# A change to a kernel

A Trainium2 kernel in raw Bass. Each change is traced through the code before it is run; then its result is given, and at the end why.

## The inputs

From the reference program:

~~~python
D_MODEL = 1024
BATCH = 1
SEQ = 1024
DEPTH = 1
DEC_BATCH = 8
DEC_SEQ = 4
PAST_LEN = 4096
PAGE_SIZE = 128
MIX_ATTN = D_MODEL // 2
N_HEADS = 8
HEAD_DIM = MIX_ATTN // N_HEADS
N_KV_HEADS = 2
GROUP = N_HEADS // N_KV_HEADS
CONV_CH = D_MODEL - MIX_ATTN
CONV_W = 31
CMP_BLOCK = 32
CMP_STRIDE = 16
CMP_HID = 2 * HEAD_DIM
SLC_BLOCK = 64
TOP_K = 16
WINDOW = 512
Q_BLOCK = 128
D_FF = 4 * D_MODEL
PLE_DIM = 256
Q_COLS = N_HEADS * HEAD_DIM
KV_COLS = 2 * N_KV_HEADS * HEAD_DIM
GATE_COLS = 3 * N_HEADS
CONV_COLS = 2 * CONV_CH
N_IN = Q_COLS + 3 * KV_COLS + GATE_COLS + CONV_COLS
EPS = 1e-6
NEG = -1e30
FORCE_BONUS = 1e4
kernel_name = "nsa_conformer_parallel_heads_step"
F32 = jnp.float32
~~~

The reference program's inputs, by name, type and shape:

~~~text
x_prompt: float32 [1, 1024, 1024]
x_sample: float32 [8, 4, 1024]
p_prompt: float32 [1, 1, 1024, 256]
p_sample: float32 [1, 8, 4, 256]
cache_cmp_kv: float32 [1, 320, 128, 2, 2, 64]
cache_slc_kv: float32 [1, 320, 128, 2, 2, 64]
cache_win_kv: float32 [1, 8, 512, 2, 2, 64]
state_conv: float32 [1, 8, 30, 512]
page_table: int32 [8, 32]
g_attn: float32 [1, 1024]
w_in: float32 [1, 1024, 2328]
w_cmp1: float32 [1, 2, 32, 64, 128]
w_cmp2: float32 [1, 2, 128, 64]
pe_cmp: float32 [1, 2, 32, 64]
conv_w: float32 [1, 31, 512]
conv_b: float32 [1, 512]
ln_conv_g: float32 [1, 512]
ln_conv_b: float32 [1, 512]
w_out: float32 [1, 1024, 1024]
g_mlp: float32 [1, 1024]
w_up: float32 [1, 1024, 4096]
w_down: float32 [1, 4096, 1024]
g_ple: float32 [1, 1024]
w_ple: float32 [1, 256, 1024]
w_ple_gate: float32 [1, 1024, 1024]
g_final: float32 [1024]
~~~

## The kernel

This version passes the check below. Parts that the changes do not touch are left out, as marked.

~~~python
from contextlib import ExitStack
import concourse.bass as bass
from concourse import mybir
ALU = mybir.AluOpType
ACT = mybir.ActivationFunctionType
AX_X = mybir.AxisListType.X
F32 = mybir.dt.float32
F32R = mybir.dt.float32r
I32 = mybir.dt.int32
ds = bass.ds
P = 128
D = 1024
KT = D // P
T = 1024
QB = T // P
B, NEW = 8, 4
SR = B * NEW
R = T + SR
NCH = 3
CH = R // NCH
PAST, PAGE = 4096, 128
NPG = PAST // PAGE
N_POOL = 320
H, KVH, G, DH = 8, 2, 4, 64
PAIRS = H // KVH
KVC = 2 * KVH * DH
C, CW = 512, 31
CT = C // P
# ... lines 29 to 35 left out
FF = 4 * D
# ... lines 37 to 43 left out
def after(eng, sem, n):
    if isinstance(n, int) and n <= 0:
        return
    eng.wait_ge(sem, n)
# ... lines 48 to 59 left out
    def sem(self, name):
        s = self.nc.alloc_semaphore(name=name)
        self.sems.append(s)
        return s
# ... lines 64 to 90 left out
        c.ident = keep("ident", [P, P])
# ... lines 92 to 95 left out
        c.conv_v = keep("conv_v", [P, 3, CT])
# ... lines 97 to 104 left out
        c.QB = keep("QB", [P, B, 32])
# ... lines 106 to 114 left out
class Weights:
    def __init__(self, c, name, off, raw_slots=1, nk=KT, split_off=None):
        self.c, self.nk, self.raw_slots = c, nk, raw_slots
        self.raw = [c.at(f"{name}_raw{s}", [P, nk, P], F32, off + 512 * nk * s) for s in range(raw_slots)]
        o = off + 512 * nk * raw_slots if split_off is None else split_off
        self.hi = [c.at(f"{name}_hi{s}", [P, nk, P], F32R, o + 512 * nk * s) for s in range(2)]
        o += 1024 * nk
        self.lo = [c.at(f"{name}_lo{s}", [P, nk, P], F32R, o + 512 * nk * s) for s in range(2)]
        self.loaded = [c.sem(f"{name}_loaded{s}") for s in range(raw_slots)]
        self.hi_ready = c.sem(f"{name}_hi_ready")
        self.lo_ready = c.sem(f"{name}_lo_ready")
        self.done = c.sem(f"{name}_gemm_done")
        self.free = c.sem(f"{name}_psum_free")
    def load(self, sp, t, s, parts):
        rs = s % self.raw_slots
        after(sp, self.lo_ready, t - self.raw_slots + 1)
        for index, src in parts:
            sp.dma_start(self.raw[rs][index], src).then_inc(self.loaded[rs], 16)
    def split_hi(self, act, t, s, n_parts, nk=None):
# ... lines 134 to 138 left out
        self.c.nc.scalar.activation(self.hi[s][:, 0:nk, :], self.raw[rs][:, 0:nk, :], ACT.Copy).then_inc(self.hi_ready, 1)
    def split_lo(self, pool, t, s, nk=None):
        nk = nk or self.nk
        after(pool, self.hi_ready, t + 1)
        self.c.nc.gpsimd.tensor_tensor(self.lo[s][:, 0:nk, :], self.raw[s % self.raw_slots][:, 0:nk, :],
                                       self.hi[s][:, 0:nk, :].bitcast(F32), ALU.subtract).then_inc(self.lo_ready, 1)
    def multiply(self, pe, t, s, ps, xhi, xlo, nk=None, before=None):
# ... lines 146 to 156 left out
        mm.then_inc(self.done, 1)
# ... lines 158 to 163 left out
A_OFF = AREA + 64000
W1_OFF = A_OFF + 2 * 33792
WRAW_OFF = W1_OFF + 16 * K1
REST_OFF = WRAW_OFF + 4096
LATE_OFF = AREA + 149504
VW, VS, VC, KC, KS, KW = range(4, 10)
TILES = [("b", 0), ("a", 0), ("kv", KC), ("b", 1), ("a", 1), ("kv", VC), ("b", 2), ("a", 2), ("kv", VS), ("b", 3), ("a", 3), ("kv", VW),
         ("kv", KS), ("kv", KW), ("q", 0), ("q", 1), ("q", 2), ("q", 3), ("gate", 0)]
KV_COLUMNS = {KC: 0, VC: 1, KS: 2, VS: 3, KW: 4, VW: 5}
NT = len(TILES)
NR = QB + 1
# ... lines 175 to 177 left out
IN_TILE = {1: ("xT6", "xT7"), 2: ("xT8", "xT2"), 3: ("xT3", "xT4"), 4: ("xT5",), 6: ("state",), 12: ("conv",),
           14: ("rows0", "rows1", "rows2"), 15: ("rows3", "rows4", "rows5"), 16: ("rows6", "rows7", "rows8")}
NQD = NPG // 8
UNITS = [(None, 0), (None, 1)] + [(b, ch) for b in range(B) for ch in range(4)]
# ... lines 182 to 187 stand in the diff
    b = UNITS[u][0]
    return [0, 0] if b is None else [1 + NQD * b + q for q in range(NQD)]
def head_of(u, k):
    b, ch = UNITS[u]
    return 2 * ch + k if b is None else ch
def turns_before(u):
    return 2 * min(u, 2) + NQD * max(0, u - 2)
def n_rows(r):
    return P if r < QB else SR
def sent(r):
    return (3 if r >= QB // 2 else 2) if r < QB else 2 + B
def sent_from(slot, upto):
    return 16 * sum(sent(r) for r in range(slot, upto + 1, 2))
def front(c):
# ... lines 202 to 232 left out
    peT = c.at("peT", [P, 32], F32, REST_OFF + 1024)
# ... lines 234 to 237 left out
    w1hi = [c.at("w1hi0", [P, 16, P], F32R, W1_OFF), c.at("w1hi1", [P, 16, P], F32R, A_OFF + 33792 + 16 * K1)]
    w1lo = [c.at("w1lo0", [P, 16, P], F32R, W1_OFF + 8 * K1), c.at("w1lo1", [P, 16, P], F32R, A_OFF + 33792 + 24 * K1)]
    w1raw = [c.at("w1raw0", [P, 16, P], F32, W1_OFF + 8 * K1), c.at("w1raw1", [P, 16, P], F32, A_OFF + 33792 + 24 * K1)]
    raw_at = (proj_at(VW), proj_at(VW) + 8 * K1, U_OFF, U_OFF + 8 * K1)
    relaid_at = (A_OFF + 33792, A_OFF + 33792 + 8 * K1, PROJ_OFF, PROJ_OFF + 8 * K1)
    raw = [c.at(f"raw{s}", [P, 4, 8 * DH], F32, raw_at[s]) for s in range(4)]
    relaid = [c.at(f"relaid{s}", [P, 4, 8 * DH], F32, relaid_at[s]) for s in range(4)]
    NC = 16 * NPG // 2
    Xhi = [c.at(f"Xhi{s}", [P, 8, NC + 2], F32R, A_OFF + 8256 * s) for s in range(2)]
    Xlo = [c.at(f"Xlo{s}", [P, 8, NC + 2], F32R, A_OFF + 8256 * (2 + s)) for s in range(2)]
    hid = c.at("hid", [P, 2, NC], F32, WRAW_OFF)
    c.q = c.at("q_back", [P, PAIRS, R], F32, U_OFF)
    W = Weights(c, "win", WRAW_OFF, split_off=KCS_OFF)
# ... lines 251 to 257 left out
    loaded, made, masked, const_turned = c.sem("small_loaded"), c.sem("const_made"), c.sem("const_masked"), c.sem("const_turned")
# ... lines 259 to 263 left out
    read = [c.sem("bank_a_read"), c.sem("bank_b_read")]
    x_hi = c.sem("x_hi_ready")
    x_sent = [c.sem(f"x_sent{s}") for s in range(4)]
    free = [c.sem("bank0_free"), c.sem("bank1_free")]
    conv_step = c.sem("conv_step")
    u_zero, s_new, s_made, s_added = c.sem("u_zeroed"), c.sem("sampled_u_ready"), c.sem("sampled_tap_made"), c.sem("sampled_tap_added")
    crow_sent, v_kept = c.sem("crow_sent"), c.sem("v_rows_kept")
# ... lines 271 to 277 stand in the diff
    mm_done, gelu_done, l2_done, l2_kept = c.sem("layer1_done"), c.sem("gelu_done"), c.sem("layer2_done"), c.sem("layer2_kept")
    ln_added, ln_summed, ln_centred, ln_sq, ln_var, ln_stat, ln_scaled, ln_done = (c.sem("ln_added"), c.sem("ln_summed"), c.sem("ln_centred"), c.sem("ln_squared"), c.sem("ln_var"),
                                                                       c.sem("ln_stat"), c.sem("ln_scaled"), c.sem("ln_done"))
    ln_half = c.sem("ln_half_added")
    kv_out = (("prompt_cmp", "sample_cmp"), ("prompt_slc", "sample_slc"), ("prompt_win", "sample_win"))
    conv_taps = CT * CW
    cs_pages = a["cache_cmp_kv"].rearrange("o n (q e) c h d -> (o n) q (e c h d)", e=2)
    cp_pages = a["prompt_cmp"].rearrange("o b (n q e) c h d -> (o b n) q (e c h d)", e=2, q=DH)
    with (nc.psum_tensor("ps_p0", [P, NCH, 512], F32) as ps0, nc.psum_tensor("ps_p1", [P, NCH, 512], F32) as ps1,
# ... lines 287 to 289 left out
        ps_x, ps_h, ps_o = (ps1[:, 0, :], ps1[:, 1, :]), (ps1[:, 2, :], ps0[:, 0, :]), (ps0[:, 1, :], ps0[:, 2, :])
        def u_ready(eng, r):
            t = TILES.index(("a", r))
            eng.wait_ge(free[t % 2], t // 2 + 1)
        def both_read(eng, name):
            for half in range(2):
                eng.wait_ge(read[half], aux(name) + 1)
# ... lines 297 to 304 stand in the diff
                eng.wait_ge(s_added, CW)
                eng.wait_ge(turned[1], aux("conv") + 1)
            elif g >= 4:
                eng.wait_ge(relaid_ready, g - 3)
            if g == 0:
                pages = [cp_pages[n:n + 1] for n in range(4 * part, 4 * part + 4)]
            else:
                b, q = (g - 1) // NQD, (g - 1) % NQD
                _, at = nc.values_load_multi_w_load_instructions(
                    c.pages[0:1, ds(b * NPG + (8 * q + 4 * part), 4)], engines=[engine_type], min_val=0, max_val=N_POOL - 1)
                pages = [cs_pages[ds(page, 1)] for page in at]
            for n, page in enumerate(pages):
                half, i = n % 2, 2 * part + n // 2
                eng.dma_start(raw[s][DH * half:DH * half + DH, i, :], page.rearrange("o q f -> (o q) f")).then_inc(raw_loaded[part][s], 16)
        @block.sync
        def _(sp):
            def rows(r):
                src = a["x_prompt"][0, P * r:P * r + P, :] if r < QB else a["x_sample"].rearrange("b t f -> (b t) f")
                sp.dma_start(x_rows[r][0:n_rows(r), :], src).then_inc(x_loaded[r], 16)
            def weights(t):
                kind, n = TILES[t]
                if kind == "q":
                    parts = [((slice(0, P), slice(0, KT), slice(DH * e, DH * e + DH)), w_in[:, :, DH * n + e * G * DH:DH * n + e * G * DH + DH]) for e in range(2)]
                else:
                    col = {"b": COL_CONV + C + P * n, "a": COL_CONV + P * n, "kv": COL_KV + P * KV_COLUMNS.get(n, 0), "gate": COL_GATE}[kind]
                    parts = [((slice(0, P), slice(h, h + 4)), w_in[:, h:h + 4, col:col + P]) for h in (0, 4)]
                W.load(sp, t, t % 2, parts)
            def store_rows(r):
                both_read(sp, f"rows{r}")
                for e, (name_p, name_s) in enumerate(kv_out):
                    src = rowbuf[r % 2][:, KVC * e:KVC * e + KVC]
                    if r < QB:
                        r0 = P * r - (WIN if e == 2 else 0)
                        if r0 >= 0:
                            sp.dma_start(a[name_p][0, 0, r0:r0 + P].rearrange("t c h d -> t (c h d)"), src).then_inc(rows_sent[r % 2], 16)
                    elif e < 2:
                        sp.dma_start(a[name_s][0].rearrange("b t c h d -> (b t) (c h d)"), src[0:SR, :]).then_inc(rows_sent[r % 2], 16)
                    else:
                        for b in range(B):
                            sp.dma_start(a[name_s][0, b, WIN - NEW:WIN].rearrange("t c h d -> t (c h d)"),
                                         src[NEW * b:NEW * b + NEW, :]).then_inc(rows_sent[r % 2], 16)
# ... lines 346 to 358 left out
            weights(16)
            for r in range(3):
                store_rows(r)
            weights(17)
# ... lines 363 to 373 stand in the diff
            load_quad(sp, mybir.EngineType.SP, 0, 2)
            load_quad(sp, mybir.EngineType.SP, 0, 3)
            sp.wait_ge(free[0], 10)
            for e in range(3):
# ... lines 378 to 382 left out
            for g in range(4, 1 + NQD * B):
                load_quad(sp, mybir.EngineType.SP, 0, g)
            sp.wait_ge(relaid_ready, NQD * B)
# ... lines 386 to 390 left out
        def _(pool):
            nc.gpsimd.memset(c.ident[:], 0.0).then_inc(made, 1)
# ... lines 393 to 401 left out
            nc.gpsimd.iota(t_i[0:DH, 12:16], pattern=[[1, PAIRS]], base=127 + 1 - 3, channel_multiplier=0).then_inc(made, 1)
            pool.wait_ge(made, 8)
            nc.gpsimd.iota(t_i[DH:P, 12:16], pattern=[[1, PAIRS]], base=127 + 5 - 3, channel_multiplier=0).then_inc(made, 1)
            pool.wait_ge(made, 9)
            nc.gpsimd.memset(u[:, :, 0:HIST], 0.0).then_inc(u_zero, 1)
            nc.gpsimd.memset(c.QB[:], 0.0).then_inc(zeroed, 1)
# ... lines 408 to 416 left out
            def tap(k):
                if k == 0:
                    pool.wait_ge(s_new, CT)
                    both_read(pool, "state")
                    pool.wait_ge(masked, 10)
# ... lines 422 to 426 left out
                other = y_s if k else c.conv_v[:, 0, :].rearrange("p (k o t) -> p k o t", o=1, t=1).to_broadcast(shape)
                nc.gpsimd.tensor_tensor(y_s, s_prod[k % 2][:], other, ALU.add).then_inc(s_added, 1)
            def rows_v(r):
                both_read(pool, f"rows{r}")
                out = c.V[:, r, :, :] if r < QB else c.Vn[0:SR, :, :]
                nc.gpsimd.tensor_copy(out, rowbuf[r % 2][0:n_rows(r), 256:768].rearrange("p (e f) -> p e f", e=2)[:, :, P:2 * P]).then_inc(v_kept, 1)
            for r in range(CT):
                new_u(r)
            for k in range(12):
                tap(k)
            for r in range(NR):
                rows_v(r)
                for k in range(12 + 2 * r, 14 + 2 * r):
# ... lines 440 to 446 stand in the diff
                nc.gpsimd.memset(Xhi[s][:, :, 128:132].bitcast(F32), 0.0).then_inc(padded, 1)
# ... lines 448 to 454 stand in the diff
            act.dma_start(g_row[:], a["g_attn"]).then_inc(g_loaded, 16)
            for n, name in enumerate(("g_attn", "g_mlp", "g_ple")):
                act.dma_start(t_rows[n * KT:(n + 1) * KT, :], a[name].rearrange("o (k p) -> (o k) p", p=P)).then_inc(loaded, 16)
            act.dma_start(t_rows[3 * KT:4 * KT, :], a["g_final"].rearrange("(k p) -> k p", p=P)).then_inc(loaded, 16)
            for n, name in enumerate(("conv_b", "ln_conv_g", "ln_conv_b")):
                act.dma_start(t_rows[32 + n * CT:32 + (n + 1) * CT, :], a[name].rearrange("o (k p) -> (o k) p", p=P)).then_inc(loaded, 16)
# ... lines 461 to 465 left out
            for cc in range(2):
                act.dma_start(w2[:, cc, :], a["w_cmp2"][0, cc]).then_inc(w2_loaded, 16)
# ... lines 468 to 477 left out
            def high(r):
                n = n_rows(r)
                for half in range(2):
                    act.wait_ge(turned[half], aux(f"xn{r}") + 1)
                    nc.scalar.activation(Ahi[:, 4 * half:4 * half + 4, P * r:P * r + n], small[half][:, 0:4 * n].rearrange("p (k n) -> p k n", n=n),
                                         ACT.Copy).then_inc(x_hi, 1)
# ... lines 484 to 504 left out
            def keep_state():
                for s in range(2):
                    act.wait_ge(turned[s], aux("state") + 1)
                    nc.scalar.activation(us[:, :, 4 * s:4 * s + 4, 0:HIST], small[s][:, 0:480].rearrange("p (k b t) -> p k b t", k=CT, b=4),
                                         ACT.Copy).then_inc(read[s], 1)
            def keep_conv():
                for e in range(2):
                    act.wait_ge(turned[e], aux("conv") + 1)
                    nc.scalar.activation(crow[:, e, :], small[e][0:SR, :], ACT.Copy).then_inc(read[e], 1)
            def keep_rows(r):
                n = n_rows(r)
                if r >= 2:
                    act.wait_ge(v_kept, r - 1)
                    act.wait_ge(rows_sent[r % 2], sent_from(r % 2, r - 2))
                for half, (o, w) in enumerate(((0, 512), (512, 256))):
                    act.wait_ge(turned[half], aux(f"rows{r}") + 1)
                    nc.scalar.activation(rowbuf[r % 2][0:n, o:o + w], small[half][0:n, 0:w], ACT.Copy).then_inc(read[half], 1)
            def epilogue(t):
                kind, n = TILES[t]
                act.wait_ge(W.done, t + 1)
                src = ps[t % 2][:, :, 0:CH]
                if kind == "b":
                    nc.scalar.activation(three(u[:, n, HIST:HIST + R]), src, ACT.Sigmoid).then_inc(free[t % 2], 1)
                elif kind == "kv":
                    nc.scalar.activation(three(c.proj[:, n, :]), src, ACT.Copy).then_inc(free[t % 2], 1)
                elif kind == "q":
                    nc.scalar.activation(three(c.proj[:, n, :]), src, ACT.Copy, scale=c.qscale[:, n:n + 1]).then_inc(free[t % 2], 1)
# ... lines 532 to 537 stand in the diff
            for half in range(2):
                nc.scalar.activation(g_rows[:, 512 * half:512 * half + 512], small[half][:], ACT.Copy).then_inc(g_kept, 1)
            for batch in X_BATCHES:
                square(batch[0])
                root(batch[0])
                for r in batch:
# ... lines 544 to 549 left out
                    elif r == 2:
# ... lines 551 to 557 left out
            for t in range(2, NT):
# ... lines 559 to 569 left out
                if t == 8:
# ... lines 571 to 573 left out
                    act.dma_start(w1raw[0][:], a["w_cmp1"][0, 0].rearrange("(j e) d n -> (e d) j n", e=2)).then_inc(w1_loaded[0], 16)
                if t == 10:
                    act.wait_ge(w1_loaded[0], 16)
                    nc.scalar.activation(w1hi[0][:], w1raw[0][:], ACT.Copy).then_inc(w1_hi, 1)
                if t == 14:
                    act.wait_ge(free[0], 7)
                    act.wait_ge(free[1], 7)
                    for e in range(2):
                        nc.scalar.activation(c.KnT[:, e, :], c.proj[:, KS + e, T:R], ACT.Copy)
                if t == 18:
                    act.wait_ge(zeroed, 1)
                    act.wait_ge(free[1], 9)
                    act.wait_ge(free[0], 9)
                    for e in range(KVH):
                        for g in range(G):
                            h = G * e + g
                            i = nc.scalar.activation(c.QB[DH * e:DH * e + DH, :, NEW * h:NEW * h + NEW],
# ... lines 591 to 613 stand in the diff
                cc = head_of(n, 0) // 2
                act.wait_ge(mm_done, n + 1)
                if n >= 2:
                    act.wait_ge(l2_done, n - 1)
                if b is None:
                    nc.scalar.activation(c.pe_bias[:, cc:cc + 1], ps_h[n % 2][:, 128:129], ACT.Copy).then_inc(bias_kept, 1)
                    act.wait_ge(bias_kept, cc + 1)
                nc.scalar.activation(hid[:, n % 2, 0:w], ps_h[n % 2][:, 0:w], ACT.Gelu_apprx_tanh,
                                     bias=c.pe_bias[:, cc:cc + 1]).then_inc(gelu_done, 1)
            def norm(n):
                j, step = divmod(n - FIRST_NORM, 3)
                if 0 <= j < NCH and step == 2:
                    act.wait_ge(ln_centred, j + 1)
                    nc.scalar.activation(lsq[:], c.y[:, :, CH * j:CH * j + CH], ACT.Square).then_inc(ln_sq, 1)
# ... lines 628 to 643 stand in the diff
            gelu(NU - 1)
        @block.tensor
        def _(pe):
            NG = 3 * KT
            def group(t, m, js):
                if t < NT - 1:
                    k, (w, x) = m // 3, ((W.hi, Ahi), (W.hi, Alo), (W.lo, Ahi))[m % 3]
                elif m < KT:
                    k, w, x = m, W.hi, Alo
                else:
                    k, w, x = (m - KT) // 2, (W.hi, W.lo)[m % 2], Ahi
                for j in js:
                    mm = nc.tensor.matmul(ps[t % 2][:, j, 0:CH], w[t % 2][:, k, :], x[:, k, CH * j:CH * j + CH], start=(m == 0), stop=(m == NG - 1))
# ... lines 657 to 659 left out
            def side(name):
# ... lines 661 to 687 left out
                else:
                    n = n_rows(r)
                    pe.wait_ge(free[1], 7)
                    pe.wait_ge(free[0], 7)
                    for half, tiles in enumerate(((KC, VC, KS, VS), (KW, VW))):
                        begin(half, name)
                        for m, t in enumerate(tiles):
                            mm = nc.tensor.transpose(small[half][0:n, P * m:P * m + P], c.proj[:, t, P * r:P * r + n], c.ident[:])
                        mm.then_inc(turned[half], 1)
            def first_rows(r):
                pe.wait_ge(x_loaded[r], 16)
                for half in range(2):
                    bank = (ps0[:, 1, :], ps0[:, 2, :], ps1[:, 0, :], ps1[:, 1, :])[2 * r + half]
# ... lines 701 to 706 stand in the diff
                nc.tensor.matmul(small[half][:], c.ones[0:1, :], g_row[:, 512 * half:512 * half + 512], start=True, stop=True).then_inc(g_spread, 1)
            first_rows(0)
            pe.wait_ge(g_kept, 2)
            side("xn0")
# ... lines 711 to 714 left out
            for k in range(CT):
                nc.tensor.transpose(ps1[:, 2, 64 + 32 * k:64 + 32 * k + CW], t_conv[:, P * k:P * k + P], c.ident[0:CW, 0:CW])
            nc.tensor.transpose(ps1[:, 2, 192:224], pe_rows[:, :], c.ident[0:32, 0:32])
            nc.tensor.transpose(ps1[:, 2, 0:44], t_rows[0:44, :], c.ident[0:44, 0:44]).then_inc(const_turned, 1)
            first_sides = {(1, 0, 15): ("xn3",), (1, 0, 23): ("xn4", "xn5"), (1, 1, 7): ("xn6",), (1, 1, 15): ("xn7",), (1, 1, 23): ("xn8",),
                           (0, 2, 15): ("xT6",), (1, 2, 7): ("xT7",)}
            for j in range(NCH):
                if j == NCH - 1:
                    pe.wait_ge(masked, 11)
                both_read(pe, f"xn{3 * j + 2}")
                for t in range(2):
                    if j == 0:
                        pe.wait_ge(W.lo_ready, t + 1)
                        if t:
                            pe.wait_ge(x0_kept, 4)
                    for m in range(NG):
                        mm = group(t, m, (j,))
                        if j == NCH - 1 and m == NG - 1:
                            mm.then_inc(W.done, 1)
                        for name in first_sides.get((t, j, m), ()):
                            side(name)
            for t in range(2, NT):
                pe.wait_ge(W.lo_ready, t + 1)
                pe.wait_ge(free[t % 2], t // 2)
                sides = dict(zip((5, 12, 19), IN_TILE.get(t, ())))
                for m in range(NG):
                    mm = group(t, m, range(NCH))
                    if t == NT - 1 and m == KT - 1:
                        mm.then_inc(alo_read, 1)
                    if m == NG - 1:
# ... lines 745 to 780 stand in the diff
                b, ch = UNITS[n]
                pe.wait_ge(gelu_done, n + 1)
                if n >= 2:
                    pe.wait_ge(l2_kept, n - 1)
                elif n == 0:
                    pe.wait_ge(w2_loaded, 32)
                    pe.wait_ge(free[0], 10)
                out = ps_o[n % 2]
                if b is None:
                    for h in range(KVH):
                        x = hid[:, n % 2, 64 * h:64 * h + 64]
                        if ch == 0:
                            mm = nc.tensor.matmul(out[DH * h:DH * h + DH, 0:64], w2[:, 0, :], x, start=True, stop=True)
# ... lines 794 to 801 left out
            def norm(n):
                j, step = divmod(n - FIRST_NORM, 3)
                if 0 <= j < NCH and step == 1:
# ... lines 805 to 807 left out
                    nc.tensor.matmul(ps_a[:, 0:CH], c.ones[:], lsq[:, 0, :], start=True, stop=True).then_inc(ln_summed, 1)
                elif 1 <= j <= NCH and step == 0:
                    pe.wait_ge(ln_added, 2 * j)
                    if j == 1:
                        pe.wait_ge(read[1], aux("rows8") + 1)
                    else:
                        pe.wait_ge(ln_stat, j - 1)
# ... lines 815 to 821 stand in the diff
                        norm(n)
                if n == 1:
                    pe.wait_ge(free[0], 10)
                    begin(0, "gate")
                    for r in range(QB):
                        mm = nc.tensor.transpose(ps_a[:, 24 * r:24 * r + 24], gT[0:24, P * r:P * r + P], c.ident[0:24, 0:24])
# ... lines 828 to 835 left out
        def _(dve):
            V_ = nc.vector
            dve.wait_ge(made, 9)
            V_.tensor_scalar(c.slope[:].bitcast(I32), t_i[:, 0:H], 23, None, ALU.logical_shift_left).then_inc(masked, 1)
            V_.tensor_scalar(c.qscale[:].bitcast(I32), t_i[:, 12:16], 23, None, ALU.logical_shift_left).then_inc(masked, 1)
            V_.tensor_scalar(t_j[:, 0:1], t_i[:, 8:9], 2, 7, ALU.logical_shift_right, ALU.bitwise_and).then_inc(masked, 1)
            dve.wait_ge(masked, 3)
            V_.tensor_scalar(t_j[:, 1:2], t_j[:, 0:1], -1.0, 126.0, ALU.mult, ALU.add).then_inc(masked, 1)
            dve.wait_ge(masked, 4)
            V_.tensor_scalar(c.row_slope[:].bitcast(I32), t_j[:, 1:2], 23, None, ALU.logical_shift_left).then_inc(masked, 1)
            dve.wait_ge(masked, 5)
            V_.tensor_scalar(c.neg_slope[:], c.slope[:], -1.0, None, ALU.mult).then_inc(masked, 1)
            V_.tensor_scalar(c.neg_row_slope[:], c.row_slope[:], -1.0, None, ALU.mult).then_inc(masked, 1)
            def constants():
                dve.wait_ge(const_turned, 1)
                V_.tensor_copy(c.gains[:].rearrange("p a k -> p (a k)"), ps1[:, 2, 0:32]).then_inc(masked, 1)
                V_.tensor_copy(c.conv_v[:].rearrange("p a k -> p (a k)"), ps1[:, 2, 32:44]).then_inc(masked, 1)
                V_.tensor_copy(c.conv_w[:], ps1[:, 2, 64:64 + CT * 32].rearrange("p (k w) -> p k w", w=32)[:, :, 0:CW]).then_inc(masked, 1)
                V_.tensor_copy(peT[:], ps1[:, 2, 192:224]).then_inc(masked, 1)
# ... lines 855 to 861 left out
            def scale(r):
# ... lines 863 to 869 left out
            def low(r):
                n = n_rows(r)
                for half in range(2):
                    dve.wait_ge(x_hi, 2 * r + half + 1)
                    x = (slice(0, P), slice(4 * half, 4 * half + 4), slice(P * r, P * r + n))
                    V_.tensor_tensor(Alo[x], small[half][:, 0:4 * n].rearrange("p (k n) -> p k n", n=n), Ahi[x].bitcast(F32),
                                     ALU.subtract).then_inc(read[half], 1)
            done = [0] * CT
            steps = [0]
            last = [None] * CT
            def tap():
# ... lines 881 to 886 left out
                if n == 0:
# ... lines 888 to 890 left out
                    dve.wait_ge(masked, 10)
# ... lines 892 to 900 left out
            def gated(t):
                n = TILES[t][1]
                dve.wait_ge(free[(t - 1) % 2], (t - 1) // 2 + 1)
                dve.wait_ge(W.done, t + 1)
                x = three(u[:, n, HIST:HIST + R])
                V_.tensor_tensor(x, ps[t % 2][:, :, 0:CH], x, ALU.mult).then_inc(free[t % 2], 1)
                ready[0] = n + 1
            def weights_low(t):
                dve.wait_ge(W.hi_ready, t + 1)
                V_.tensor_tensor(W.lo[t % 2][:], W.raw[0][:], W.hi[t % 2][:].bitcast(F32), ALU.subtract).then_inc(W.lo_ready, 1)
# ... lines 911 to 923 left out
            for t in range(1, NT):
                if t > 1:
                    tap()
                if t + 1 < NT:
# ... lines 928 to 930 left out
                if TILES[t][0] == "a":
                    gated(t)
                if t == 12:
                    dve.wait_ge(w1_hi, 1)
# ... lines 935 to 945 stand in the diff
                x = (slice(0, P), slice(0, 8), slice(64 * k, 64 * k + 64))
                V_.tensor_tensor(Xlo[n % 2][x], ps_x[v % 2].rearrange("p (n j) -> p j n", j=8), Xhi[n % 2][x].bitcast(F32), ALU.subtract).then_inc(lo_ready, 1)
            def relay(g):
                s = g % 4
                for part in range(2):
                    dve.wait_ge(raw_loaded[part][s], 64 * (g // 4 + 1))
                if g == 0:
                    dve.wait_ge(alo_read, 1)
                elif g == 2:
                    dve.wait_ge(q_out, 16)
                    dve.wait_ge(qb_ready, 1)
                elif g == 4:
                    dve.wait_ge(pages_turned, 4)
                elif g > 4:
                    dve.wait_ge(pages_turned, 4 + NQD * 4 * ((g - 5) // NQD) + 3 * NQD + (g - 5) % NQD + 1)
                for i in range(4):
                    x = V_.tensor_copy(relaid[s][:, i, :].rearrange("p (m e d) -> p m e d", e=2, d=DH),
                                       raw[s][:, i, :].rearrange("p (e m d) -> p m e d", e=2, d=DH))
                x.then_inc(relaid_ready, 1)
            def keep(n):
                b, ch = UNITS[n]
# ... lines 967 to 973 left out
                elif ch < 2:
                    V_.tensor_copy(c.KcS[head, b, :], ps_o[n % 2][head, 0:NC]).then_inc(l2_kept, 1)
                else:
                    V_.tensor_copy(c.VcS[:, :, b, head], ps_o[n % 2][:, 0:2 * DH].rearrange("p (f d) -> p f d", d=DH)).then_inc(l2_kept, 1)
            def norm(n):
                j, step = divmod(n - FIRST_NORM, 3)
                if 0 <= j < NCH:
# ... lines 981 to 985 left out
                    if step == 0:
                        if j:
                            dve.wait_ge(ln_var, j)
                        else:
                            dve.wait_ge(s_added, CW)
                            dve.wait_ge(conv_step, conv_taps)
                            dve.wait_ge(rows_sent[0], sent_from(0, QB))
                            dve.wait_ge(rows_sent[1], sent_from(1, QB))
                            dve.wait_ge(v_kept, NR)
                        added(c.y[:, :, part], 2 * j + 1)
                    elif step == 1:
                        dve.wait_ge(ln_summed, j + 1)
                        V_.scalar_tensor_tensor(out=c.y[:, :, part], in0=ps_a[:, 0:CH].rearrange("p (o n) -> p o n", o=1).to_broadcast([P, CT, CH]),
                                                scalar=-1.0 / C, in1=c.y[:, :, part], op0=ALU.mult, op1=ALU.add).then_inc(ln_centred, 1)
                    else:
                        dve.wait_ge(ln_sq, j + 1)
                        added(lsq, 2 * j + 2)
# ... lines 1003 to 1029 stand in the diff
                    V_.tensor_copy(c.gate_p[:].rearrange("p q g -> p (q g)"), ps_a[:, 0:24 * QB]).then_inc(gate_kept, 1)
                if n >= 2:
                    keep(n - 2)
                norm(n)
            keep(NU - 2)
            keep(NU - 1)
class NextNorm:
    def __init__(self, c, name, gain, x_ready, sq, before=0):
        self.c, self.gain, self.sq = c, gain, sq
        self.x_ready, self.before = x_ready, before
        self.hi = c.sem(f"{name}_next_hi")
        self.lo = c.sem(f"{name}_next_lo")
        self.sq_ready = c.sem(f"{name}_sq_ready")
        self.added = c.sem(f"{name}_sq_added")
    def act(self, act, j, s):
# ... lines 1045 to 1050 left out
        nc.scalar.activation(c.Ahi2[:, ds(j, 1), :].rearrange("p o r -> p (o r)"), x, ACT.Copy,
                             scale=c.gains[:, self.gain, ds(j, 1)]).then_inc(self.hi, 1)
        nc.scalar.activation(self.sq[s][:], x, ACT.Square).then_inc(self.sq_ready, 1)
    def dve(self, dve, j, s):
        c, nc = self.c, self.c.nc
        after(dve, self.hi, j + 1)
        nc.vector.scalar_tensor_tensor(out=c.Alo2[:, ds(j, 1), :].rearrange("p o r -> p (o r)"), in0=c.xT[:, ds(j, 1), :].rearrange("p o r -> p (o r)"),
                                       scalar=c.gains[:, self.gain, ds(j, 1)],
                                       in1=c.Ahi2[:, ds(j, 1), :].rearrange("p o r -> p (o r)").bitcast(F32), op0=ALU.mult, op1=ALU.subtract).then_inc(self.lo, 1)
# ... lines 1060 to 1067 left out
class InverseRms:
# ... lines 1069 to 1071 left out
    def pe(self, pe, ps, j):
# ... lines 1073 to 1077 left out
        c.nc.tensor.matmul(ps[:, self.banks[j], 0:CH], c.ones[:], c.rstd[:, CH * j:CH * j + CH], start=True, stop=True).then_inc(self.summed, 1)
    def act(self, act):
        act.wait_ge(self.stat, NCH)
        self.c.nc.scalar.activation(self.out[:], self.out[:], ACT.Sqrt).then_inc(self.stat, 1)
    def dve(self, dve, ps):
        for j in range(NCH):
            dve.wait_ge(self.summed, j + 1)
            self.c.nc.vector.tensor_scalar(self.out[:, CH * j:CH * j + CH], ps[:, self.banks[j], 0:CH], 1.0 / D, EPS, ALU.mult, ALU.add).then_inc(self.stat, 1)
        dve.wait_ge(self.stat, NCH + 1)
        self.c.nc.vector.reciprocal(self.out[:], self.out[:]).then_inc(self.stat, 1)
        dve.wait_ge(self.stat, NCH + 2)
class Lead:
    def __init__(self, last, n_tiles, W, parts, sizes):
        self.last, self.n, self.W, self.parts, self.sizes = last, n_tiles, W, parts, sizes
    def sp(self, sp, s):
        sp.wait_ge(self.last.lo_ready, self.n - 1 + s)
# ... lines 1094 to 1132 left out
RAW_PLACE = (AREA + 8192, RAW_OFF, HIY_OFF, HIY_OFF + 8192, AREA)
def attend(c, ps):
# ... lines 1135 to 1144 left out
    raw = [c.at(f"s_raw{s}", [P, 8, 256], F32, RAW_PLACE[s]) for s in range(5)]
# ... lines 1146 to 1188 left out
    UNITS = [(g, i) for g in range(G) for i in range(QB)]
# ... lines 1190 to 1193 left out
        at = branch_columns(i)
# ... lines 1195 to 1197 left out
    NG = len(groups)
# ... lines 1199 to 1261 left out
    W = c.W_out
# ... lines 1263 to 1271 left out
    raw_loaded = [c.sem(f"s_raw_loaded{s}") for s in range(5)]
# ... lines 1273 to 1278 left out
    def page(h, bb, j):
# ... lines 1280 to 1294 left out
    def on_pool(pool):
# ... lines 1296 to 1320 left out
        def bias(z):
# ... lines 1322 to 1346 left out
    def on_pe(pe):
# ... lines 1348 to 1372 left out
        def turn(k):
            n, b0 = groups[k]
            blocks = BLOCKS[n][b0:b0 + 2]
            pe.wait_ge(scaled, 6 * n + max({1: 2, 2: 4, 0: 6}[br] for br, _, _ in blocks))
            ps = bank(("p", k))
            for j, (_, _, col) in enumerate(blocks):
                for e in range(KVH):
                    mm = nc.tensor.transpose(ps[:, P * (2 * j + e):P * (2 * j + e) + P], S[UNITS[n][1]][:, e, col:col + P], c.ident[:])
            mm.then_inc(t_done, 1)
# ... lines 1382 to 1582 left out
        V_ = nc.vector
# ... lines 1584 to 1812 left out
def out_projection(c, ps):
    nc, a = c.nc, c.a
    hi = lambda k: c.y_hi[:, k - PAIRS, :] if k >= PAIRS else c.mix_hi_part[:, k, :]
    lo = lambda k: c.y_lo[:, k - PAIRS, :] if k >= PAIRS else c.mix_lo_part[:, k, :]
    x_back = c.sem("x_back")
    sq = [c.at(f"sq_o{s}", [P, R], F32, AREA + 33792 + 4224 * s) for s in range(2)]
    W = c.W_out
# ... lines 1820 to 1885 left out
def mlp(c, ps):
# ... lines 1887 to 1890 left out
    W, before = c.W_mlp, c.W_out
# ... lines 1892 to 1894 left out
    NG = FF // P // 4
# ... lines 1896 to 1924 left out
    half = (slice(0, P), slice(0, 4))
# ... lines 1926 to 2057 left out
    W, before, ssq, sq = c.W_ple, c.W_mlp, c.rstd, c.sq
# ... lines 2059 to 2069 left out
        part = USES[n][0]
# ... lines 2071 to 2242 left out
        V_ = nc.vector
# ... lines 2244 to 2315 left out
~~~

## The check

Each version is built for the chip and then run in the instruction-level simulator with its race detector on. The run must end, and the outputs must be finite and agree with the reference within bounds. A version can fail by a data race, a semaphore race, a deadlock, NaN or inf, wrong values, a read of memory that it has not written, or a refusal by the build. The simulator fills memory that was never written with NaN and refuses most reads of bytes that still belong to an earlier tile.

## Change 1, to the kernel above

~~~diff
--- before.py
+++ after.py
@@ -182,6 +182,8 @@
 NU = len(UNITS)
 FIRST_NORM = 4
 LAST_NORM = FIRST_NORM + 3 * NCH + 1
+SCALE_UNITS = (LAST_NORM + 1, LAST_NORM + 2, LAST_NORM + 4)
+SILU_UNITS = (LAST_NORM + 5, LAST_NORM + 6)
 def aux(name):
     return AUX.index(name)
 def quads_of(u):
@@ -271,7 +273,7 @@
     rows_sent = [c.sem(f"rows_sent{s}") for s in range(2)]
     zeroed, qb_ready, gate_kept, g_moved = c.sem("sampled_zeroed"), c.sem("qb_ready"), c.sem("gate_kept"), c.sem("gates_moved")
     alo_read, q_out, c.q_back = c.sem("a_lo_read"), c.sem("q_spilled"), c.sem("q_back")
-    w1_loaded, w1_hi, w1_lo, w2_loaded = [c.sem("w1_loaded0"), c.sem("w1_loaded1")], c.sem("w1_hi"), c.sem("w1_lo"), c.sem("w2_loaded")
+    w1_late, w1_loaded, w1_hi, w1_lo, w2_loaded = c.sem("w1_late_loaded"), [c.sem("w1_loaded0"), c.sem("w1_loaded1")], c.sem("w1_hi"), c.sem("w1_lo"), c.sem("w2_loaded")
     raw_loaded = [[c.sem(f"raw_loaded_{queue}{s}") for s in range(4)] for queue in ("sp", "pool")]
     padded, pe_hi, pe_lo, bias_kept = c.sem("x_padded"), c.sem("pe_hi"), c.sem("pe_lo"), c.sem("bias_kept")
     relaid_ready, pages_turned, hi_ready, lo_ready = c.sem("relaid_ready"), c.sem("pages_turned"), c.sem("cs_hi_ready"), c.sem("cs_lo_ready")
@@ -297,8 +299,9 @@
         def load_quad(eng, engine_type, part, g):
             s = g % 4
             if g == 0:
-                eng.wait_ge(rows_sent[0], sent_from(0, QB))
-                eng.wait_ge(rows_sent[1], sent_from(1, QB))
+                eng.wait_ge(rows_sent[0], sent_from(0, QB - 2))
+                eng.wait_ge(rows_sent[1], sent_from(1, QB - 1))
+            elif g == 1:
                 eng.wait_ge(turned[1], aux("rows8") + 1)
             elif g == 2:
                 eng.wait_ge(conv_step, conv_taps)
@@ -363,11 +366,13 @@
             for r in range(3, 6):
                 store_rows(r)
             weights(18)
-            for r in range(6, 9):
+            for r in range(6, 8):
                 store_rows(r)
             sp.wait_ge(pages_loaded, 16)
-            load_quad(sp, mybir.EngineType.SP, 0, 0)
-            load_quad(sp, mybir.EngineType.SP, 0, 1)
+            for g in (1, 0):
+                for part in range(2):
+                    load_quad(sp, mybir.EngineType.SP, part, g)
+            store_rows(8)
             sp.wait_ge(free[0], 9)
             sp.wait_ge(free[1], 9)
             sp.dma_start(q_dram, c.proj[:, 0:PAIRS, :].rearrange("p g r -> p (g r)")).then_inc(q_out, 16)
@@ -440,7 +445,7 @@
                     tap(k)
             tap(CW - 1)
             pool.wait_ge(pages_loaded, 16)
-            for g in range(2):
+            for g in range(2, 4):
                 load_quad(pool, mybir.EngineType.Pool, 1, g)
             pool.wait_ge(W.done, NT)
             for s in range(2):
@@ -448,7 +453,7 @@
                 nc.gpsimd.memset(Xlo[s][:, :, 128:132].bitcast(F32), 0.0).then_inc(padded, 1)
                 nc.gpsimd.memset(Xhi[s][:, :, NC:NC + 2].bitcast(F32), 0.0).then_inc(padded, 1)
                 nc.gpsimd.memset(Xlo[s][:, :, NC:NC + 2].bitcast(F32), 0.0).then_inc(padded, 1)
-            for g in range(2, 1 + NQD * B):
+            for g in range(4, 1 + NQD * B):
                 load_quad(pool, mybir.EngineType.Pool, 1, g)
         @block.scalar
         def _(act):
@@ -532,6 +537,28 @@
                 elif kind == "gate":
                     act.wait_ge(crow_sent, 32)
                     nc.scalar.activation(three(gT[0:3 * H, :]), ps[t % 2][0:3 * H, :, 0:CH], ACT.Sigmoid).then_inc(free[t % 2], 1)
+            def silu(n, k):
+                if n in SILU_UNITS and k % 2 == 1:
+                    act.wait_ge(ln_scaled, NCH)
+                    t = 2 * SILU_UNITS.index(n) + k // 2
+                    nc.scalar.activation(c.y[:, t, :], c.y[:, t, :], ACT.Silu, bias=c.conv_v[:, 2, t:t + 1],
+                                         scale=c.conv_v[:, 1, t:t + 1]).then_inc(ln_done, 1)
+            def hi(n):
+                for k, g in enumerate(quads_of(n)):
+                    v = turns_before(n) + k
+                    act.wait_ge(pages_turned, v + 1)
+                    if n >= 2:
+                        act.wait_ge(mm_done, n - 1)
+                    elif n == 0:
+                        act.wait_ge(W.done, NT)
+                    nc.scalar.activation(Xhi[n % 2][:, :, 64 * k:64 * k + 64], ps_x[v % 2].rearrange("p (n j) -> p j n", j=8), ACT.Copy).then_inc(hi_ready, 1)
+                    silu(n, k)
+            def pe_high(cc):
+                if cc == 0:
+                    act.wait_ge(padded, 8)
+                    act.wait_ge(masked, 11)
+                nc.scalar.activation(Xhi[cc][:, :, 128:130].rearrange("p j x -> p x j"), peT[:, 16 * cc:16 * cc + 16].rearrange("p (x j) -> p x j", j=8),
+                                     ACT.Copy).then_inc(pe_hi, 1)
             act.wait_ge(made, 5)
             nc.scalar.activation(warm[:], c.eps[:], ACT.Sqrt)
             act.wait_ge(g_spread, 2)
@@ -591,23 +618,15 @@
                                                      c.proj[DH * e:DH * e + DH, g, T:R].rearrange("p (b t) -> p b t", t=NEW), ACT.Copy)
                     i.then_inc(qb_ready, 1)
                     act.wait_ge(alo_read, 1)
-                    act.dma_start(w1raw[1][:], a["w_cmp1"][0, 1].rearrange("(j e) d n -> (e d) j n", e=2)).then_inc(w1_loaded[1], 16)
+                    act.dma_start(w1raw[1][:, 0:8, :], a["w_cmp1"][0, 1, 0:16].rearrange("(j e) d n -> (e d) j n", e=2)).then_inc(w1_loaded[1], 16)
+                    act.dma_start(w1raw[1][:, 8:16, :], a["w_cmp1"][0, 1, 16:32].rearrange("(j e) d n -> (e d) j n", e=2)).then_inc(w1_late, 16)
+                    act.wait_ge(w1_loaded[1], 16)
+                    nc.scalar.activation(w1hi[1][:, 0:8, :], w1raw[1][:, 0:8, :], ACT.Copy).then_inc(w1_hi, 1)
+                    hi(0)
+                    pe_high(0)
                 if TILES[t][0] != "a":
                     epilogue(t)
-            act.wait_ge(padded, 8)
-            act.wait_ge(masked, 11)
-            for cc in range(2):
-                nc.scalar.activation(Xhi[cc][:, :, 128:130].rearrange("p j x -> p x j"), peT[:, 16 * cc:16 * cc + 16].rearrange("p (x j) -> p x j", j=8),
-                                     ACT.Copy).then_inc(pe_hi, 1)
-            def hi(n):
-                for k, g in enumerate(quads_of(n)):
-                    v = turns_before(n) + k
-                    act.wait_ge(pages_turned, v + 1)
-                    if n >= 2:
-                        act.wait_ge(mm_done, n - 1)
-                    elif n == 0:
-                        act.wait_ge(W.done, NT)
-                    nc.scalar.activation(Xhi[n % 2][:, :, 64 * k:64 * k + 64], ps_x[v % 2].rearrange("p (n j) -> p j n", j=8), ACT.Copy).then_inc(hi_ready, 1)
+            pe_high(1)
             def gelu(n):
                 b = UNITS[n][0]
                 w = NC if b is not None else 128
@@ -628,16 +647,12 @@
                 if n == LAST_NORM:
                     act.wait_ge(ln_stat, NCH)
                     nc.scalar.activation(rs[:], rs[:], ACT.Sqrt).then_inc(ln_stat, 1)
-                if n == LAST_NORM + 4:
-                    act.wait_ge(ln_scaled, NCH)
-                    for k in range(CT):
-                        nc.scalar.activation(c.y[:, k, :], c.y[:, k, :], ACT.Silu, bias=c.conv_v[:, 2, k:k + 1],
-                                             scale=c.conv_v[:, 1, k:k + 1]).then_inc(ln_done, 1)
             for n in range(NU):
-                hi(n)
-                if n == 0:
-                    act.wait_ge(w1_loaded[1], 16)
-                    nc.scalar.activation(w1hi[1][:], w1raw[1][:], ACT.Copy).then_inc(w1_hi, 1)
+                if n:
+                    hi(n)
+                if n == 1:
+                    act.wait_ge(w1_late, 16)
+                    nc.scalar.activation(w1hi[1][:, 8:16, :], w1raw[1][:, 8:16, :], ACT.Copy).then_inc(w1_hi, 1)
                 if n:
                     gelu(n - 1)
                 norm(n)
@@ -701,6 +716,20 @@
                     for k in range(4):
                         mm = nc.tensor.transpose(bank[:, P * k:P * k + P], x_rows[r][:, P * (4 * half + k):P * (4 * half + k) + P], c.ident[:])
                     mm.then_inc(x0_turned, 1)
+            def turn(n, part):
+                quads = quads_of(n)
+                half = len(quads) // 2
+                for k in range(half * part, half * part + half):
+                    g, ch, v = quads[k], head_of(n, k), turns_before(n) + k
+                    if ch == 0:
+                        pe.wait_ge(relaid_ready, g + 1)
+                    if v >= 2:
+                        pe.wait_ge(lo_ready, v - 1)
+                    elif v == 0:
+                        pe.wait_ge(free[1], 9)
+                    for i in range(4):
+                        mm = nc.tensor.transpose(ps_x[v % 2][:, P * i:P * i + P], relaid[g % 4][:, i, P * ch:P * ch + P], c.ident[:])
+                    mm.then_inc(pages_turned, 1)
             pe.wait_ge(made, 5)
             pe.wait_ge(g_loaded, 16)
             for half in range(2):
@@ -745,36 +774,40 @@
                         mm.then_inc(W.done, 1)
                     if m in sides:
                         side(sides[m])
-            def turn(n, part):
-                quads = quads_of(n)
-                half = len(quads) // 2
-                for k in range(half * part, half * part + half):
-                    g, ch, v = quads[k], head_of(n, k), turns_before(n) + k
-                    if ch == 0:
-                        pe.wait_ge(relaid_ready, g + 1)
-                    if v >= 2:
-                        pe.wait_ge(lo_ready, v - 1)
-                    elif v == 0:
-                        pe.wait_ge(free[1], 9)
-                    for i in range(4):
-                        mm = nc.tensor.transpose(ps_x[v % 2][:, P * i:P * i + P], relaid[g % 4][:, i, P * ch:P * ch + P], c.ident[:])
-                    mm.then_inc(pages_turned, 1)
+                    if t == NT - 1 and m == NG - 4:
+                        turn(0, 0)
+                        turn(0, 1)
             def layer1(n, part):
                 cc = head_of(n, 0) // 2
-                w = NC if UNITS[n][0] is not None else 130
-                if part == 0:
+                w = NC
+                if part == 0 and n == 0:
+                    pe.wait_ge(hi_ready, 2)
+                    pe.wait_ge(pe_hi, 1)
+                    pe.wait_ge(w1_lo, 1)
+                elif part == 0:
                     pe.wait_ge(lo_ready, turns_before(n + 1))
                     if n >= 2:
                         pe.wait_ge(gelu_done, n - 1)
-                    if n < 2:
-                        pe.wait_ge(pe_lo, n + 1)
-                        pe.wait_ge(w1_lo, n + 1)
                     if n == 1:
+                        pe.wait_ge(pe_lo, 2)
+                        pe.wait_ge(w1_lo, 2)
                         pe.wait_ge(free[0], 10)
-                for j in range(8 * part, 8 * part + 8):
-                    xs = slice(j // 8, j // 8 + w)
-                    for m, (ws, x) in enumerate(((w1hi, Xhi), (w1hi, Xlo), (w1lo, Xhi))):
-                        mm = nc.tensor.matmul(ps_h[n % 2][:, 0:w], ws[cc][:, j, :], x[n % 2][:, j % 8, xs], start=(j == 0 and m == 0), stop=(j == 15 and m == 2))
+                elif n == 1:
+                    pe.wait_ge(w1_lo, 3)
+                kinds = ((w1hi, Xhi), (w1hi, Xlo), (w1lo, Xhi))
+                js = range(8 * part, 8 * part + 8)
+                if part == 0 and n == 0:
+                    order = [(j, m) for j in js for m in (0, 2)] + [(j, 1) for j in js]
+                else:
+                    order = [(j, m) for j in js for m in range(3)]
+                for at, (j, m) in enumerate(order):
+                    if part == 0 and n == 0 and at == 16:
+                        turn(1, 0)
+                        pe.wait_ge(lo_ready, 2)
+                        pe.wait_ge(pe_lo, 1)
+                    ws, x = kinds[m]
+                    mm = nc.tensor.matmul(ps_h[n % 2][:, 0:w], ws[cc][:, j, :], x[n % 2][:, j % 8, slice(j // 8, j // 8 + w)],
+                                          start=(j == 0 and m == 0), stop=(j == 15 and m == 2))
                 if part == 1:
                     mm.then_inc(mm_done, 1)
             def layer2(n):
@@ -815,7 +848,8 @@
                     nc.tensor.matmul(ps_b[:, 0:CH], c.ones[:], lsq[:, 0, :], start=True, stop=True).then_inc(ln_var, 1)
             for n in range(NU):
                 for part in range(2):
-                    turn(n, part)
+                    if n >= 2 or (n, part) == (1, 1):
+                        turn(n, part)
                     if n:
                         layer1(n - 1, part)
                     if part == 0:
@@ -935,11 +969,6 @@
                     V_.tensor_tensor(w1lo[0][:], w1raw[0][:], w1hi[0][:].bitcast(F32), ALU.subtract).then_inc(w1_lo, 1)
             while steps[0] < conv_taps:
                 tap()
-            for cc in range(2):
-                dve.wait_ge(pe_hi, cc + 1)
-                x = (slice(0, P), slice(0, 8), slice(128, 130))
-                V_.tensor_tensor(Xlo[cc][x].rearrange("p j x -> p x j"), peT[:, 16 * cc:16 * cc + 16].rearrange("p (x j) -> p x j", j=8),
-                                 Xhi[cc][x].rearrange("p j x -> p x j").bitcast(F32), ALU.subtract).then_inc(pe_lo, 1)
             def lo(n, k):
                 v = turns_before(n) + k
                 dve.wait_ge(hi_ready, v + 1)
@@ -1003,27 +1032,46 @@
                 if 1 <= j <= NCH and step == 0:
                     dve.wait_ge(ln_var, j)
                     V_.tensor_scalar(rs[:, CH * j - CH:CH * j], ps_b[:, 0:CH], 1.0 / C, EPS, ALU.mult, ALU.add).then_inc(ln_stat, 1)
-                j = n - LAST_NORM - 1
-                if 0 <= j < NCH:
-                    part = slice(CH * j, CH * j + CH)
+            def norm_scale(n, k):
+                if n not in SCALE_UNITS or k % 2 == 0:
+                    return
+                j = SCALE_UNITS.index(n)
+                part = slice(CH * j, CH * j + CH)
+                if k == 1:
                     dve.wait_ge(ln_stat, NCH + 1 + j)
                     V_.reciprocal(rs[:, part], rs[:, part]).then_inc(ln_stat, 1)
+                else:
                     dve.wait_ge(ln_stat, NCH + 2 + j)
                     V_.tensor_tensor(c.y[:, :, part], c.y[:, :, part], rs[:, part].rearrange("p (o n) -> p o n", o=1).to_broadcast([P, CT, CH]),
                                      ALU.mult).then_inc(ln_scaled, 1)
+            def value_weights_low(half):
+                dve.wait_ge(w1_hi, 2 + half)
+                js = slice(8 * half, 8 * half + 8)
+                V_.tensor_tensor(w1lo[1][:, js, :], w1raw[1][:, js, :], w1hi[1][:, js, :].bitcast(F32), ALU.subtract).then_inc(w1_lo, 1)
             relay(0)
+            relay(1)
+            value_weights_low(0)
+            lo(0, 0)
+            lo(0, 1)
+            for cc in range(2):
+                dve.wait_ge(pe_hi, cc + 1)
+                x = (slice(0, P), slice(0, 8), slice(128, 130))
+                V_.tensor_tensor(Xlo[cc][x].rearrange("p j x -> p x j"), peT[:, 16 * cc:16 * cc + 16].rearrange("p (x j) -> p x j", j=8),
+                                 Xhi[cc][x].rearrange("p j x -> p x j").bitcast(F32), ALU.subtract).then_inc(pe_lo, 1)
+            relay(2)
             for n in range(NU):
                 b, ch = UNITS[n]
                 for k, g in enumerate(quads_of(n)):
-                    lo(n, k)
-                    if b is None:
-                        relay(1 + 2 * n + k)
+                    if n:
+                        lo(n, k)
+                    if n == 1:
+                        relay(3 + k)
                     elif ch == 3 and b + 1 < B and k % 2 == 1:
                         relay(g + NQD - 1)
                         relay(g + NQD)
-                if n == 0:
-                    dve.wait_ge(w1_hi, 2)
-                    V_.tensor_tensor(w1lo[1][:], w1raw[1][:], w1hi[1][:].bitcast(F32), ALU.subtract).then_inc(w1_lo, 1)
+                    norm_scale(n, k)
+                if n == 1:
+                    value_weights_low(1)
                 if n == 2:
                     dve.wait_ge(turned[0], aux("gate") + 1)
                     dve.wait_ge(g_moved, 48)
~~~

### Trace

1. The diff, hunk by hunk.
- Constants: `SCALE_UNITS` = (15, 16, 18), `SILU_UNITS` = (19, 20), from `LAST_NORM` = 4 + 9 + 1 = 14.
- New semaphore `w1_late`.
- `load_quad`: quad 0 waits on `rows_sent` for fewer rows; the `turned[1]` wait moves to quad 1 (`raw[0]`, `raw[1]`).
- SP: loads both parts of quads 1 and 0, then `store_rows(8)`.
- Pool: first loads quads 2 and 3; the later loop starts at 4.
- ACT: new `silu`, `pe_high`; `hi` moves up (`Xhi`, `ps_x`, `c.y`).
- ACT at t == 18: the `w1raw[1]` load is split in halves; `hi(0)`, `pe_high(0)` come before `epilogue(18)`.
- ACT: the Silu block leaves `norm`; the second half of `w1hi[1]` is made at n == 1.
- PE: `turn` moves up; `turn(0, 0)`, `turn(0, 1)` are issued at m = 20 of tile 18.
- PE `layer1`: `w = NC` for every unit, new waits, new matmul order, `turn(1, 0)` inside.
- PE loop skips the turns already issued.
- DVE: the `pe_lo` block moves; `norm_scale`, `value_weights_low` are new; relay and lo order changes.

2. Quad 0 reads `cp_pages`, which is `prompt_cmp`. QB = 8. `sent_from(0, 6)` = 16·(2+2+3+3) = 160 and `sent_from(1, 7)` = 160: rows 0 to 7, which are all that write `prompt_cmp`. Can row 8's increments fill the count of `rows_sent[0]`? SP issues `store_rows(8)` only after its own wait at 160 has passed, so 160 is met by rows 0 to 6 alone. Closed.

3. `raw[0]` and `raw[1]` lie at `proj_at(VW)` onward, read by the `rows` transposes. Quad 0 lost its `turned[1]` wait, but `for g in (1, 0)` issues quad 1 first on SP, and quad 1 waits on `turned[1]` at `aux("rows8") + 1`. Quad 0's DMAs are issued behind that wait. The DMAs on `raw_loaded[part][s]` are four per quad part, 64 in all, matching `64 * (g // 4 + 1)` in `relay`.

4. Deadlock inside tile 18. PE at m = 20 waits on `relaid_ready` ≥ 1. `relay(0)` needs quad 0 and `alo_read`, incremented at m = 7. Quad 0 needs rows 6, 7 stored and the `rows8` transposes, which `IN_TILE` puts in tile 16. ACT's `hi(0)` waits on `pages_turned` 1 and `W.done` ≥ 19, which PE gives at m = 23 without ACT. `w1_loaded[1]` depends, beyond earlier work, on `alo_read` only. Pool gives `padded` after quads 2, 3 and `W.done`; quad 2's waits are on `conv_step`, `s_added`, `turned[1]`, all earlier work. No cycle in the printed lines.

5. PSUM for the early turns. Tile 18 accumulates in `ps[0]`; `ps_x` is `ps1[:, 0, :]` and `ps1[:, 1, :]`, other banks. Turn v = 0 waits on `free[1]` ≥ 9, the epilogue of tile 17. The open accumulation group in `ps0` is untouched. Turn v = 2 waits on `lo_ready` ≥ 1, and `lo(0, 0)` waits on `hi_ready`, so both readers of `ps_x[0]` are done.

6. `w1_hi` and `w1_lo` counts. `w1_hi`: 1 at t == 10, 2 for half 0, 3 for half 1; `value_weights_low` waits on 2 + half. `w1_lo`: 1, 2, 3. `layer1(1, 0)` uses j = 0..7 with wait 2, `layer1(1, 1)` j = 8..15 with wait 3. Counts match.

7. The width. The old line was `w = NC if UNITS[n][0] is not None else 130`; now `w = NC` = 16·32/2 = 256 for units 0 and 1 too. `layer1(0, 0)` reads `x[0][:, j % 8, 0:256]`, part 1 reads 1:257. Who writes `Xhi[0]`, shape [P, 8, 258], before that?
- `hi(0)`: `quads_of(0)` = [0, 0], k = 0, 1, columns 0:128.
- Pool memsets: 128:132 and 256:258.
- `pe_high(0)`: 128:130.
Columns 132:256 have no writer under `Xhi[0]` until `hi(2)`, with k = 2, 3. The same holds for `Xlo[0]` (`lo(0, 0)`, `lo(0, 1)`, `pe_lo`, memsets) and for `Xhi[1]`, `Xlo[1]` until unit 3. The old width 130 reached column 130 at most, inside the 128:132 padding.

8. What those bytes hold. `Xhi[0]` sits at `A_OFF`, `Xhi[1]` at +8256, `Xlo` at +16512 and +24768, ending at 33024, under 33792. `W1_OFF = A_OFF + 2 * 33792` and 8·1056·4 = 33792 show the region holds two activation arrays; `hi` waits on `W.done` ≥ NT before its first write, and the buffers at `A_OFF + 33792` wait on `alo_read`, which places `Ahi` under the X tensors. The declaration of `Ahi` is left out. Either way, columns 132:256 were not written as `Xhi[0]`: they hold another tensor's data or nothing.

9. Following the read. The first matmul of `layer1(0, 0)`, (j, m) = (0, 0), waits on `hi_ready` 2, `pe_hi` 1, `w1_lo` 1, then reads `Xhi[0][:, 0, 0:256]`. It cannot be preceded by `hi(2)`, which waits on `mm_done` ≥ 1 from this very unit. So the read of 132:256 meets foreign bytes on every schedule. The simulator refuses most reads of bytes that still belong to an earlier tile. Numerically the extra output columns 130:256 are unused, since `gelu` takes `w` = 128 and the bias column 128, so only that refusal, not a wrong value, would show. Columns 130:132 are covered by `padded` ≥ 8 through `pe_hi`.

10. Remaining places. `relay(1)` writes `relaid[1]` behind `relay(0)`'s `alo_read` wait on DVE. Relay order is 0, 1, 2, then 3, 4 at n = 1. `relay(4)` waits on `pages_turned` 4, given by `turn(1, 1)` after `layer1(0, 0)`, which needs `hi_ready` 2, `pe_hi` 1, `w1_lo` 1, `lo_ready` 2 and `pe_lo` 1. The test `if n == 1 ... elif ch == 3 and b + 1 < B` never evaluates `b + 1` with b None, as ch is 0 at n = 0. Pool's quad 3 prints no wait of its own but follows quad 2's waits on the same queue.

11. `norm_scale`: `ln_stat` is 4 after the Sqrt at n = 14; j = 0 waits 4, increments to 5, multiply waits 5; j = 2 waits 6, then 7. `silu` at units 19, 20 with k = 1, 3 gives t = 0, 1, 2, 3, each behind `ln_scaled` ≥ 3, reached at unit 18, k = 3. `lo(18, 3)` needs only `hi(18)`, issued before the first `silu`. No cycle.

12. Weighing. Semaphore counts, DMA ordering and PSUM banks close on printed lines. The one open fault is the widened `w = NC` in `layer1` for units 0 and 1: the first matmul reads `Xhi[0]` columns 132:256 that no instruction has written under that name, on every schedule. The forecast is a refused read of another tile's data. The doubt is whether tensors placed by `c.at`, whose body is left out, are tracked by owner; if not, the unused columns would let the run pass.

Verdict before the run: it reads memory that it has not written, or goes out of bounds (chance of passing: 24 in 100).

### Result

The version read memory that it had not written, or went out of bounds.

~~~text
RuntimeError: Attempt to read data for sbuf tensor Xhi0_132 (id: 89) accessed memory that's potentially conflicting with
  - Ahi_98 (line 59, 
~~~

## Trying a fix

Steps 7 to 9 hold. The refused tensor `Xhi0_132` (id: 89) is `Xhi[0]`; the conflicting `Ahi_98`, whose entry breaks off after "line 59,", is the older tensor. `w = NC` must again be 130 for units without a batch.

~~~diff
--- before.py
+++ after.py
@@ -780,5 +780,5 @@
             def layer1(n, part):
                 cc = head_of(n, 0) // 2
-                w = NC
+                w = NC if UNITS[n][0] is not None else 130
                 if part == 0 and n == 0:
                     pe.wait_ge(hi_ready, 2)
~~~

Units 0 and 1 then read columns 0:130 and 1:131, all written by `hi`, `pe_high` and the memsets, or on the low side by `lo`, the `pe_lo` block and the memsets. `gelu` still finds its 128 columns and column 128. No semaphore count or address changes. The remaining risk is a fault that the early refusal hid, in the reordered quads, the shared `raw_loaded` semaphores or the later norm steps; the printed waits speak for a pass. Chance of passing: 82 in 100.

The patched version stopped with an error in the simulator.

~~~text
RuntimeError: Attempt to update semaphore #168 raw_loaded_pool0 in software dma but it must start at 0 and instead its value is 64
~~~

### A second try, on top of the first

The first fault is gone: the width repair let the run pass the read of `Xhi0_132`, and a fault that it hid now shows. `raw_loaded_pool0` (#168) is `raw_loaded[1][0]`. The change lets SP load part 1 of quad 0, and its four DMAs of 16 leave 64 there. Pool then makes its own first increment of it for quad 4, in software DMA, where it must start at 0. The setting-off lines are `for part in range(2):` and its `load_quad(sp, ..., part, g)`; quad 1 does the same to `raw_loaded[1][1]`. SP's loads of both parts must count on semaphores that Pool's DMAs never raise. `raw_loaded[0][s]` serves, once `relay` expects 64 more there and 64 less on the Pool side for slots 0 and 1. This keeps both parts on SP.

~~~diff
--- before.py
+++ after.py
@@ -319,5 +319,5 @@
             for n, page in enumerate(pages):
                 half, i = n % 2, 2 * part + n // 2
-                eng.dma_start(raw[s][DH * half:DH * half + DH, i, :], page.rearrange("o q f -> (o q) f")).then_inc(raw_loaded[part][s], 16)
+                eng.dma_start(raw[s][DH * half:DH * half + DH, i, :], page.rearrange("o q f -> (o q) f")).then_inc(raw_loaded[0 if g < 2 else part][s], 16)
         @block.sync
         def _(sp):
@@ -978,5 +978,5 @@
                 s = g % 4
                 for part in range(2):
-                    dve.wait_ge(raw_loaded[part][s], 64 * (g // 4 + 1))
+                    after(dve, raw_loaded[part][s], 64 * (g // 4 + 1 + ((1 - 2 * part) if s < 2 else 0)))
                 if g == 0:
                     dve.wait_ge(alo_read, 1)
~~~

For quads 0 and 1 `relay` waits for 128 on the SP semaphore and, through `after`, for nothing on Pool's. Quad 4 then waits for 192 and 64, quad 32 for 640 and 512; slots 2 and 3 keep their counts. SP's increments for quads 4 and 5 come behind `relaid_ready` 1 and 2, hence after the waits at 128. Pool's semaphores start at 0. The risk is a later fault in units that neither run has yet shown, or a left-out use of these counts. Chance of passing: 84 in 100.

The patched version passed the check.

The run confirms both mends together; the patched version was not run on a chip. They cure the faults: every column read is written, and Pool's semaphores start at 0. No order is added. Given up is the 256-column width of units 0 and 1. "must again be 130" is too strong: memsets over columns 132:256 of both `Xhi` and both `Xlo` tensors, ordered before the first matmul that reads them, would also serve. For the second fault, a semaphore of its own for SP's part 1 loads is another place.

## Why change 1 failed

The first rule is the check's: most reads of bytes that still belong to an earlier tile are refused, a matmul's among them, used result or not. In the passing kernel the width 130 kept the read at column 130 or below, inside the 128:132 padding.

By the code only the checker objects to the width: each matmul forms an output column from one input column, so over part 0 and part 1 output column i takes input columns i and i + 1. The stale input columns, from 132 on, land in `ps_h` columns 131 and up, and `gelu` reads 0:128 and 128 for these units (not run on a chip).

The second rule is that a semaphore must stand at 0 when software DMA first uses it. The second run's message states it, and the Trainium skill's page "DMA: Bandwidth & Descriptors" asks the same of a DMA semaphore: keep it dedicated, and 0 at its first DMA use. Before the change each part had one issuing queue, SP for part 0 and Pool for part 1, so nothing had raised Pool's semaphores before Pool's own first load.

The trace in hindsight. Step 7 decided the first fault, by listing the writers of `Xhi[0]` against the new width; step 9 showed that `hi(2)` cannot come first. Step 8 inferred `Ahi` under the X tensors from offsets, its declaration being left out; the message confirms it. The doubt of step 12, whether tensors placed by `c.at` are tracked by owner, is settled: they are.

The trace missed the second fault. Step 3 counted the four DMAs per quad part rightly, but did not ask which queue raises each semaphore first, and step 12 took the semaphore counts as closed with one open fault left. Step 4 rested on left-out lines for Pool's schedule and `side`; the patched version ran to its end, so no hang was hidden there.

To carry over. When a change widens the slice that a matmul reads from a tensor placed over an earlier tensor's bytes, list the writers of each newly read column for the first units, including columns whose results are never used. When it moves a DMA to another queue, check besides the counts that each semaphore Pool's DMAs raise is still 0 at Pool's first one.
